# A change to a kernel

A Trainium2 kernel in raw Bass. Each change is traced through the code before it is run; then its result is given, and at the end why.

## The inputs

From the reference program:

~~~python
D_MODEL = 1024
BATCH = 1
SEQ = 512
DEPTH = 1
DEC_BATCH = 8
DEC_SEQ = 1
PAST_LEN = 4096
PAGE_SIZE = 128
HEAD_DIM = 64
ATTN_SCALE = HEAD_DIM ** -0.5
N_HEADS_A = 8
WIDTH_A = N_HEADS_A * HEAD_DIM
SB_BIAS_HI = -5.0
SB_BIAS_LO = -8.0
DILATED_GROUPS = ((128, 1), (512, 4), (2048, 16))
N_GROUPS_B = len(DILATED_GROUPS)
HEADS_PER_GROUP_B = 4
N_HEADS_B = N_GROUPS_B * HEADS_PER_GROUP_B
WIDTH_B = N_HEADS_B * HEAD_DIM
WIDTH_B_OUT = HEADS_PER_GROUP_B * HEAD_DIM
IN_WIDTH = 3 * WIDTH_A + 3 * WIDTH_B + 2 * D_MODEL
Q_BLOCK = 128
N_EXPERT_GROUPS = 4
EXPERTS_PER_GROUP = 8
N_EXPERTS = N_EXPERT_GROUPS * EXPERTS_PER_GROUP
D_EXPERT = 512
TOP_K_INNER = 2
RMS_EPS = 1e-6
kernel_name = "hybrid_stickbreak_dilated_hmoe_step"
~~~

The reference program's inputs, by name, type and shape:

~~~text
x_prompt: float32 [1, 512, 1024]
x_sample: float32 [8, 1, 1024]
cache_k_a: float32 [1, 320, 128, 8, 64]
cache_v_a: float32 [1, 320, 128, 8, 64]
page_table: int32 [8, 32]
cache_kv_b0: float32 [1, 8, 128, 2, 4, 64]
cache_kv_b1: float32 [1, 8, 512, 2, 4, 64]
cache_kv_b2: float32 [1, 8, 2048, 2, 4, 64]
g_attn: float32 [1, 1024]
w_in: float32 [1, 1024, 5888]
b_sb: float32 [1, 8]
w_br_a: float32 [1, 512, 1024]
w_br_b: float32 [1, 256, 1024]
w_o: float32 [1, 1024, 1024]
g_ffn: float32 [1, 1024]
w_group: float32 [1, 1024, 4]
b_group: float32 [1, 4]
w_expert: float32 [1, 1024, 32]
b_expert: float32 [1, 32]
w_gate_e: float32 [1, 32, 1024, 512]
w_up_e: float32 [1, 32, 1024, 512]
w_down_e: float32 [1, 32, 512, 1024]
g_final: float32 [1024]
~~~

## The kernel

This version passes the check below. Parts that the changes do not touch are left out, as marked.

~~~python
from contextlib import ExitStack
import numpy as np
import concourse.bass as bass
from concourse import mybir
F32 = mybir.dt.float32
F32R = mybir.dt.float32r
I32 = mybir.dt.int32
U32 = mybir.dt.uint32
ALU = mybir.AluOpType
ACT = mybir.ActivationFunctionType
AX = mybir.AxisListType.X
P = 128
D = 1024
KC = D // P
SEQ = 512
NB = SEQ // P
DEC = 8
TOK = SEQ + DEC
HD = 64
HA = 8
WA = HA * HD
SLOTS_B = 4
GROUPS = ((128, 1), (512, 4), (2048, 16))
NG = len(GROUPS)
HB = NG * SLOTS_B
WB = HB * HD
WBO = SLOTS_B * HD
# ... lines 28 to 33 left out
TILES = (3 * WA + 3 * WB) // P
GATE_TILES = 2 * D // P
QK_TILES = 2 * (WA + WB) // P
# ... lines 37 to 39 left out
EXPERTS = 32
E_GROUPS = 4
E_PER = EXPERTS // E_GROUPS
FF = 512
FC = FF // P
# ... lines 45 to 51 stand in the diff
OPEN = 1
NBLK = NB + 1
SLOPES = [[2.0 ** (-8.0 * (g * SLOTS_B + s + 1) / HB) for s in range(SLOTS_B)] for g in range(NG)]
def constants():
    p = np.arange(P)[:, None]
# ... lines 57 to 60 left out
    parts = {
        "ident": (p == f),
        "later_eq": (p >= f),
        "before": (p < f),
# ... lines 65 to 68 left out
        "ones": np.ones((P, P)),
        "own_head": (np.arange(WA)[None, :] // HD == p % HA),
        "iota": np.broadcast_to(np.arange(SLOT)[None, :], (P, SLOT)),
        "steps": np.broadcast_to(SLOT * (np.arange(TOK // SLOT)[None, :] + 1), (P, TOK // SLOT)),
        "pair0": (2 * t + 1) * (t < TOK),
        "pair1": (2 * t + 2) * (t < TOK),
        "token": (t + 1) * (t < TOK),
        "real": (t < TOK),
# ... lines 77 to 81 left out
        "row_bias": np.concatenate([-np.array(SLOPES[g])[None, :] * d * (P - p)
                                    for g, (_, d) in enumerate(GROUPS)], axis=1),
        "own_slot": (np.arange(WBO)[None, :] // HD == p % SLOTS_B),
# ... lines 85 to 95 left out
class Chain:
    def __init__(self, eng, sem):
        self.eng, self.sem, self.base, self.k = eng, sem, 0, 0
    def __call__(self, ins):
        self.k += 1
        ins.then_inc(self.sem, 1)
        self.eng.wait_ge(self.sem, self.base + self.k)
    def enter(self, i, per):
        self.before = self.base + self.k
        self.base, self.k = self.before + i * per, 0
    def leave(self, per, trips):
        assert self.k == per, (self.k, per)
        self.base, self.k = self.before + per * trips, 0
class Kernel:
    def __init__(self, nc, ctx, io, at):
        self.nc, self.ctx, self.io, self.at, self.sems = nc, ctx, io, at, []
    def sb(self, name, shape, dt=F32, ctx=None):
        return (ctx or self.ctx).enter_context(self.nc.sbuf_tensor(name, shape, dt))
    def ps(self, name, shape, ctx):
        return ctx.enter_context(self.nc.psum_tensor(name, shape, F32))
    def sem(self, name, ctx):
        sem = ctx.enter_context(self.nc.semaphore(name))
        self.sems.append(sem)
        return sem
    def pool_sem(self, name):
        return self.ctx.enter_context(self.nc.semaphore(name))
# ... lines 122 to 124 left out
    def const(self, name, rows=P):
        a, b = self.at[name]
        first, second = self.at["rel"][0], self.at["row_bias"][0]
        if b <= first:
            return self.consts[0:rows, a:b]
        if b <= second:
            return self.tables_b[0:rows, a - first:b - first]
        return self.tables_d[0:rows, a - second:b - second]
# ... lines 133 to 150 left out
def shift_pieces():
    out = []
    for g, (wlen, _) in enumerate(GROUPS):
# ... lines 154 to 158 left out
def shift(k, eng, pieces):
    for g, at, n in pieces:
        r = SHIFT_RUN if n % SHIFT_RUN == 0 else n
        v = lambda ap: ap.rearrange("b (n r) e -> n b (r e)", r=r)
        eng.dma_start(v(k.io[f"o_kvs{g}"][:, at:at + n, :]),
# ... lines 164 to 171 left out
def wa_of(k):
    return k.qk[:, 0:2 * WA // P, :].rearrange("p c n -> p (c n)")[:, 0:WA // P * D].rearrange("p (c n) -> p c n", n=D)
def wb_of(k):
    return k.scores[:].rearrange("p b h n -> p (b h n)").rearrange("p (c n) -> p c n", n=D)
def gate_of(k, a, b):
    flat = k.ring[:].rearrange("p s n -> p (s n)")
    at = (RING - GATES_FIRST) * ROWS_K * WA if b <= EARLY_TILES else -EARLY_TILES * 2 * TOK
    return flat[:, at + a * 2 * TOK:at + b * 2 * TOK].rearrange("p (c k n) -> p c k n", k=2, n=TOK)
def load_gates(k, sp, part):
    for what in range(2):
        a, b = ((0, EARLY_TILES), (EARLY_TILES, KC))[part]
        sp.dma_start(gate_of(k, a, b)[:, :, what], k.io["gates"].rearrange("p (k c) n -> p k c n", k=2)[:, what, a:b])\
            .then_inc(k.gates_in[part], 16)
def kv_b(k, b, g):
    i = b % (DEC // 2) * NG + g
    return k.qk[:, 2 * WA // P + 2 * (i // 2) + b // (DEC // 2), i % 2 * WBO:(i % 2 + 1) * WBO]
def load_samples_b(k, eng, what, samples, sem):
    for b in samples:
        for g, (_, d) in enumerate(GROUPS):
            eng.dma_start(kv_b(k, b, g), k.io[f"cache_kv_b{g}"][0, b].rearrange(
                "(n d) k h e -> n d k (h e)", d=d)[:, 0, what, :]).then_inc(sem, 16)
def prepare(k):
    nc = k.nc
    with ExitStack() as ctx:
        x = k.v_rows[:].rearrange("p b n -> p (b n)").rearrange("p (b n) -> p b n", n=D)
        junk = k.oT[:].rearrange("p c n -> p (c n)")[:, 0:D]
# ... lines 198 to 213 left out
        with nc.Block() as block:
# ... lines 215 to 242 left out
            def _(dve):
# ... lines 244 to 251 left out
                for b in range(NBLK):
                    r = rows_of(b)
                    dve.wait_ge(turned, b + 1)
                    dve.tensor_tensor(k.hT[:, :, b * P:b * P + r], tr[:, b % 2, :, 0:r],
                                      k.g_attn[:].unsqueeze(2).to_broadcast([P, KC, r]),
# ... lines 257 to 259 left out
                link(dve.tensor_tensor(page_f[:], page_f[:], k.const("page_of").unsqueeze(1).to_broadcast(
# ... lines 261 to 276 left out
def project(k):
    nc = k.nc
    H = TOK // 2
    N = TILES + GATE_TILES
    A = DEC * HA
    HEADS = (("q", 0, 4), ("k", 4, 8), ("v", 8, 12), ("q", 12, 18), ("k", 18, 24), ("v", 24, 30), ("gate", 30, N))
    kind = [what for what, a, b in HEADS for _ in range(a, b)]
    qk_at = {t: n for n, t in enumerate(t for t in range(N) if kind[t] in "qk")}
    with ExitStack() as ctx:
        w, w_in = k.w, k.w_in
        stage = k.sb("stage", [P, 2, TOK], ctx=ctx)
        krows = k.oT[:].rearrange("p c n -> p (c n)")[:, 0:NB * WB].rearrange("p (b n) -> p b n", b=NB)
        qrep = k.sb("q_rep", [P, DEC, WA], ctx=ctx)
# ... lines 290 to 292 left out
        rp = k.ps("rep_ps", [P, 512], ctx)
        flat = qrep[:].rearrange("p b n -> p (b n)")
        wt, run = flat[:, 0:A * PAGES], flat[:, A * PAGES:].rearrange("p (a r) -> p a r", r=ROWS_K)
        flat = k.oT[:].rearrange("p c n -> p (c n)")
# ... lines 297 to 307 left out
        def rows_at(t):
            if kind[t] == "k":
                return krows[:, :, (t - 4 if t < 8 else t - 18) * P:][:, :, 0:P]
            return k.v_rows[:, :, (t - 8 if t < 12 else t - 24 + WA // P) * P:][:, :, 0:P]
        def tile_of(t):
            return k.qk[:, qk_at[t], :] if t in qk_at else stage[:, t % 2, :]
        with nc.Block() as block:
            @block.sync
            def _(sp):
# ... lines 317 to 319 left out
                for m in range(2, N // 2):
# ... lines 321 to 324 left out
                    if m == 6:
                        sp.wait_ge(s["laid"], 8)
                        sp.dma_start(io["o_ka"].rearrange("(b p) n -> p b n", p=P), krows[:, :, 0:WA])\
                            .then_inc(k_out, 16)
                    if m == 8:
                        sp.wait_ge(s["laid"], 12)
                        sp.dma_start(io["o_va"].rearrange("(b p) n -> p b n", p=P), k.v_rows[:, :, 0:WA])\
                            .then_inc(v_out, 16)
                    if m == 14:
                        sp.wait_ge(s["laid"], 24)
                        for g in range(NG):
                            keep = min(GROUPS[g][0], SEQ) // P
                            sp.dma_start(io[f"o_kvp{g}"][:, 0:WBO].rearrange("(b p) n -> p b n", p=P),
                                         krows[:, NB - keep:NB, g * WBO:(g + 1) * WBO]).then_inc(k_out, 16)
                    if m == 17:
                        sp.wait_ge(s["laid"], 30)
                        for g in range(NG):
                            keep = min(GROUPS[g][0], SEQ) // P
                            sp.dma_start(io[f"o_kvp{g}"][:, WBO:2 * WBO].rearrange("(b p) n -> p b n", p=P),
                                         k.v_rows[:, NB - keep:NB, WA + g * WBO:WA + (g + 1) * WBO])\
                                .then_inc(v_out, 16)
                        sp.dma_start(io["o_kas"], k.samp[0:DEC, WA:2 * WA]).then_inc(k_out, 16)
                        sp.dma_start(io["o_vas"], k.samp[0:DEC, 2 * WA:3 * WA]).then_inc(v_out, 16)
                        for g, (wlen, _) in enumerate(GROUPS):
                            for c, sem in ((0, k_out), (1, v_out)):
                                at = 3 * WA + (1 + c) * WB + g * WBO
                                sp.dma_start(io[f"o_kvs{g}"][:, wlen - 1, c * WBO:(c + 1) * WBO],
                                             k.samp[0:DEC, at:at + WBO]).then_inc(sem, 16)
# ... lines 353 to 361 left out
            def _(pe):
                def turn(t):
# ... lines 364 to 370 left out
                    pe.transpose(ts[0:DEC, 0:P], tile_of(t)[:, SEQ:TOK],
                                 k.const("ident")).then_inc(s["turned"], 1)
                def later_keys():
                    pe.wait_ge(s["rep_laid"], DEC)
                    pe.wait_ge(s["totals"], 1)
                    pe.matmul(rp[:], k.const("later"), run[:, :, ROWS_K - 1], start=True, stop=False)
                    pe.matmul(rp[:], k.const("ones"), rest.rearrange("p a g -> p (a g)"), start=False,
                              stop=True).then_inc(s["later"], 1)
                for t in range(N):
# ... lines 380 to 386 left out
                    for half in range(2):
                        for c in range(KC):
                            last = pe.matmul(pp[:, j, half, 0:H], w[:, m % 2, c, j * P:(j + 1) * P],
                                             k.hT[:, c, half * H:(half + 1) * H], start=(c == 0), stop=(c == KC - 1))
# ... lines 391 to 393 left out
                    if 4 <= t < 4 + DEC:
# ... lines 395 to 399 left out
                        pe.matmul(rp[:], k.const("ident", DEC)[:, b:b + 1].to_broadcast([DEC, P]),
                                  k.samp[0:DEC, 0:WA], start=True, stop=True).then_inc(s["rep"], 1)
            @block.scalar
            def _(act):
                def keep(t):
# ... lines 405 to 412 left out
                    if kind[t] == "gate":
                        act.wait_ge(s["kept"], t + 1)
                        act.dma_start(io["gates"][:, t - TILES, :], stage[:, t % 2, :]).then_inc(gate_out[t % 2], 16)
# ... lines 416 to 423 left out
                for t in range(N):
# ... lines 425 to 427 left out
                    if 4 <= t < 4 + DEC:
                        b = t - 4
                        act.wait_ge(s["rep"], b + 1)
                        act.activation(qrep[:, b, :], rp[:], ACT.Copy).then_inc(s["rep_laid"], 1)
                    if t == N - 5:
# ... lines 433 to 435 left out
                        act.activation(wt, wt, ACT.Ln, bias=k.const("ones")[:, 0:1]).then_inc(s["logged"], 1)
# ... lines 437 to 488 left out
def attend(k):
# ... lines 490 to 515 left out
    with ExitStack() as ctx:
# ... lines 517 to 545 left out
        def used_all(eng, b):
            n = N_GROUPS + b * GROUPS_K + GROUPS_K - 1
            eng.wait_ge(k.ring_used[n % RING], n // RING + 1)
        with nc.Block() as block:
# ... lines 550 to 573 left out
            def _(pe):
# ... lines 575 to 623 left out
                def score_b(n, g):
# ... lines 625 to 628 left out
                    for i in range(2):
                        slot = 2 * j + i
# ... lines 631 to 645 left out
                def mix(n, lot):
                    if n < 0 or lot >= len(lots(n)):
                        return
                    j, qb = PAIRS[n]
                    if lot == 0:
                        if n + 2 < HA:
                            pe.wait_ge(s["z_kept"], n + 3)
                        else:
                            pe.wait_ge(s["less"], HA)
                        if n:
                            pe.wait_ge(s["y_kept"], n)
                    pe.wait_ge(s["laid"], lots_before[n] + lot + 1)
                    bl = blocks_of(qb)
                    for c, blk in enumerate(lots(n)[lot]):
                        g, kb = bl[blk]
                        for i in range(2):
                            at = WA + g * WBO + (2 * j + i) * HD
                            last = pe.matmul(mp[i * HD:(i + 1) * HD, :], k.v_rows[:, kb, at:at + HD],
                                             pt[:, (lots_before[n] + lot) % PT, c, i, :], start=(blk == 0),
                                             stop=(blk == len(bl) - 1))
                    last.then_inc(s["mixed"], 1)
# ... lines 667 to 715 left out
            def _(dve):
                def first(h):
# ... lines 718 to 728 left out
                        last = dve.tensor_tensor(soft[:, d], soft[:, d], k.const("before"), ALU.mult)
# ... lines 730 to 795 left out
            def _(act):
# ... lines 797 to 801 left out
                def softplus(h):
# ... lines 803 to 805 left out
                    act.activation(soft[:], soft[:], ACT.Ln, bias=k.const("ones")[:, 0:1]).then_inc(s["logged"], 1)
# ... lines 807 to 809 left out
                def keep_out(i):
                    act.wait_ge(s["o_made"], i + 1)
                    act.activation(k.oT[:, i, 0:SEQ], op[:], ACT.Copy).then_inc(s["o_kept"], 1)
                def keep_columns(b):
                    act.wait_ge(s["col_made"], b + 1)
                    act.activation(k.oT[:, 0:WA // P, SEQ + b], vp[:, 0:WA // P], ACT.Copy).then_inc(s["col_kept"], 1)
# ... lines 816 to 832 left out
                def keep_y(n):
                    j, qb = PAIRS[n]
                    act.wait_ge(s["mixed"], lots_before[n + 1])
                    act.activation(k.oT[:, WA // P + j, qb * P:(qb + 1) * P], mp, ACT.Copy).then_inc(s["y_kept"], 1)
# ... lines 837 to 864 left out
def merge(k):
    nc = k.nc
    BS = DEC * SLOTS_B
# ... lines 868 to 872 left out
    with ExitStack() as ctx:
# ... lines 874 to 900 left out
        ps = k.ps("mg_ps", [P, 8, 512], ctx)
# ... lines 902 to 908 left out
        with nc.Block() as block:
# ... lines 910 to 930 left out
            def _(pe):
                def replicate(b):
                    if b:
                        pe.wait_ge(s["rep_used"], b)
                    for c in range(2):
                        last = pe.matmul(ps[:, 6 + c, 0:HW], k.const("ident", DEC)[:, b:b + 1].to_broadcast([DEC, P]),
                                         k.samp[0:DEC, Q0 + c * HW:Q0 + (c + 1) * HW], start=True, stop=True)
                    last.then_inc(s["rep"], 1)
                def tile(t):
# ... lines 940 to 942 left out
                    for h in range(2):
                        for c in range(CA):
                            last = pe.matmul(ps[:, 2 * (t % 2) + h, 0:H], wa[:, c, n:n + P],
                                             k.oT[:, c, h * H:(h + 1) * H], start=(c == 0), stop=(c == CA - 1))
# ... lines 947 to 951 left out
                    for c in range(CB):
                        last = pe.matmul(ps[:, 4 + t % 2, :], wb[:, c, n:n + P], k.oT[:, CA + c, 0:SEQ],
# ... lines 954 to 983 left out
                def score_rows():
# ... lines 985 to 988 left out
                    for g in range(NG):
                        last = pe.matmul(ps[0:BS, 7, g:g + 1], dn[:, g].rearrange("p b s -> p (b s)"),
                                         k.const("ones", DEC)[:, 0:1], start=True, stop=True)
# ... lines 992 to 1000 left out
                def values():
                    pe.wait_ge(s["laid"], 1)
                    pe.wait_ge(s["values_in"], 16 * DEC * NG)
                    for g in range(NG):
                        pe.matmul(ps[0:BS, 6, 0:WBO], pn[:, g, :], k.samp[0:DEC, V0 + g * WBO:V0 + (g + 1) * WBO],
                                  start=(g == 0), stop=False)
                    for b0 in range(0, DEC, 4):
                        for g in range(NG):
                            for q in range(4):
                                last = pe.matmul(ps[q * BS:(q + 1) * BS, 6, 0:WBO], alone[:, b0 + q, g, :],
# ... lines 1011 to 1019 left out
                def samples_b():
                    pe.wait_ge(s["cols_kept"], 1)
                    for t in range(KC):
                        for c in range(CB):
                            last = pe.matmul(ps[:, 5, t * DEC:(t + 1) * DEC], wb[:, c, t * P:(t + 1) * P],
                                             k.oT[:, CA + c, SEQ:TOK], start=(c == 0), stop=(c == CB - 1))
# ... lines 1026 to 1062 left out
            def _(act):
# ... lines 1064 to 1073 left out
                def place(b):
                    r = rows_of(b)
                    act.wait_ge(s["h_turned"], b + 1)
                    act.activation(hT[:, :, b * P:b * P + r], ps[:, 2:4, :].rearrange("p a (c n) -> p (a c) n", n=P)[
                        :, :, 0:r], ACT.Copy).then_inc(s["placed"], 1)
# ... lines 1079 to 1085 left out
                place(0)
                place(1)
                norm(2)
                act.wait_ge(s["cols"], 1)
                act.activation(k.oT[:, CA:CA + CB, SEQ:TOK], ps[:, 7, 0:CB * DEC].rearrange("p (c b) -> p c b", b=DEC),
                               ACT.Copy).then_inc(s["cols_kept"], 1)
                place(2)
                norm(3)
                norm(4)
                place(3)
                place(4)
            @block.vector
            def _(dve):
                link = Chain(dve, own)
                def mix(t):
                    if t in (0, EARLY_TILES):
                        dve.wait_ge(k.gates_in[t // EARLY_TILES], 32)
                    dve.wait_ge(s["ya"], t + 1)
                    at = 2 * (t % 2)
                    dve.tensor_tensor(mixT[:, t, :].rearrange("p (h n) -> p h n", h=2),
                                      gate(t)[:, 0, :].rearrange("p (h n) -> p h n", h=2), ps[:, at:at + 2, 0:H],
                                      ALU.mult).then_inc(s["part_a"], 1)
                    dve.wait_ge(s["yb"], t + 1)
                    if t:
                        dve.wait_ge(s["mixed"], t)
                    dve.tensor_tensor(part, gate(t)[:, 1, 0:SEQ], ps[:, 4 + t % 2, :], ALU.mult)\
                        .then_inc(s["part_b"], 1)
                    dve.wait_ge(s["part_a"], t + 1)
                    dve.wait_ge(s["part_b"], t + 1)
                    dve.tensor_tensor(mixT[:, t, 0:SEQ], mixT[:, t, 0:SEQ], part, ALU.add).then_inc(s["mixed"], 1)
                def scores(b):
# ... lines 1117 to 1119 left out
                    for g in range(NG):
                        for c in range(2):
                            lo, hi = max(g * WBO, c * HW), min((g + 1) * WBO, (c + 1) * HW)
                            if lo < hi:
                                last = dve.tensor_tensor(prod[:, lo:hi], kv_b(k, b, g)[:, lo - g * WBO:hi - g * WBO],
# ... lines 1125 to 1146 left out
                link(dve.tensor_tensor(prod[0:DEC, :], k.samp[0:DEC, Q0:Q0 + WB], k.samp[0:DEC, K0:K0 + WB], ALU.mult))
                link(dve.tensor_reduce(sn[:].rearrange("p g s -> p (g s)"),
                                       prod[0:DEC, :].rearrange("p (n d) -> p n d", d=HD), axis=AX, op=ALU.add))
                for g in range(NG):
                    link(dve.tensor_tensor(dn[:, g], sn[:, g].unsqueeze(1).to_broadcast([DEC, DEC, SLOTS_B]),
                                           k.const("ident", DEC)[:, 0:DEC].unsqueeze(2).to_broadcast(
                                               [DEC, DEC, SLOTS_B]), ALU.mult))
                for t in range(KC):
                    if t >= 2:
                        scores(t - 2)
                    mix(t)
                for a, e in ((0, EARLY_TILES), (EARLY_TILES, KC)):
                    link(dve.tensor_copy(gate_s[:, a:e], gate_of(k, a, e)[:, :, 1, SEQ:TOK]))
# ... lines 1160 to 1165 left out
                for g in range(NG):
                    last = dve.scalar_tensor_tensor(
                        sc[:, g], sc[:, g], SCALE,
                        k.const("row_bias")[:, g * SLOTS_B:(g + 1) * SLOTS_B].unsqueeze(1).to_broadcast(
# ... lines 1170 to 1176 left out
                link(dve.tensor_scalar(pr[:, :, P:P + 1], ps[0:BS, 7, 0:NG].unsqueeze(2), SCALE, None, ALU.mult))
# ... lines 1178 to 1183 left out
                dve.tensor_tensor(xs[:], pr[:, :, P:P + 1].to_broadcast([BS, NG, DEC]),
                                  k.const("own_sample", BS).unsqueeze(1).to_broadcast([BS, NG, DEC]),
# ... lines 1186 to 1191 left out
                wide = [P, DEC, NG, BS]
                dve.tensor_tensor(alone[:], pt[:].unsqueeze(1).to_broadcast(wide),
                                  k.const("one_sample").rearrange("p (b n) -> p b n", b=DEC).unsqueeze(2)
                                  .to_broadcast(wide), ALU.mult).then_inc(s["laid"], 1)
                add(4)
                dve.wait_ge(s["values"], 1)
                dve.tensor_tensor(om[:], ps[:, 6, 0:WBO], k.const("own_slot"), ALU.mult).then_inc(s["own_kept"], 1)
# ... lines 1199 to 1204 left out
                dve.tensor_tensor(mixT[:, :, SEQ:TOK], mixT[:, :, SEQ:TOK], gate_s[:], ALU.add)\
# ... lines 1206 to 1213 left out
def route(k):
    nc = k.nc
    NR = E_GROUPS + EXPERTS
    MUL = TOK // SLOT
    BIG = 64.0
    done = k.done_semaphores()
    with ExitStack() as ctx:
# ... lines 1221 to 1235 left out
        both = small("both", EXPERTS)
        rank = small("rank", EXPERTS)
        tmp = small("tmp", EXPERTS)
        col = {n: small("col_" + n, 1) for n in ("rank", "full", "pos", "eid", "base", "slot", "some")}
        at_pos = [small(f"at_pos{n}", SLOT) for n in range(2)]
        at_slot = [small(f"at_slot{n}", 2 * ALL_SLOTS) for n in range(2)]
        cmp_ = k.sb("rt_cmp", [P, EXPERTS, MUL], ctx=ctx)
        more = k.sb("rt_more", [P, EXPERTS], ctx=ctx)
        upto = k.sb("rt_upto", [P, EXPERTS], ctx=ctx)
        base = k.sb("rt_base", [P, EXPERTS], ctx=ctx)
        which = k.sb("rt_which", [1, MORE, EXPERTS], ctx=ctx)
        eid = k.sb("rt_eid", [1, MORE], ctx=ctx)
        empty = k.sb("rt_empty", [SLOT, 2 * ALL_SLOTS], ctx=ctx)
        rp = k.ps("rt_rp", [P, 512], ctx)
        cp = k.ps("rt_cp", [P, 512], ctx)
        tp = k.ps("rt_tp", [P, 512], ctx)
        s = {n: k.sem("rt_" + n, ctx) for n in (
            "chosen", "exped", "ranks",
            "tables", "slots")}
        own = k.sem("rt_dve", ctx)
# ... lines 1256 to 1265 stand in the diff
                    pool.sem_clear(sem)
            @block.scalar
            def _(act):
                act.wait_ge(s["chosen"], 1)
                act.activation(eg[:], shifted[:], ACT.Exp).then_inc(s["exped"], 1)
                act.wait_ge(s["chosen"], 2)
                act.activation(e2[:], e2[:], ACT.Exp).then_inc(s["exped"], 1)
# ... lines 1273 to 1289 stand in the diff
                        n += 1
                last.then_inc(s["tables"], 1)
            @block.vector
            def _(dve):
                link = Chain(dve, own)
                tt = lambda o, a, b, op: link(dve.tensor_tensor(o, a, b, op))
                wide = lambda ap, n: ap.to_broadcast([P, NBLK, n])
                real = k.const("real").unsqueeze(2)
                iota = lambda n: k.const("iota")[:, 0:n].unsqueeze(1).to_broadcast([P, NBLK, n])
                def first_largest(vals, n, most, onehot):
                    link(dve.tensor_reduce(most[:], vals, axis=AX, op=ALU.max))
                    tt(pick[:, :, 0:n], vals, wide(most[:], n), ALU.is_equal)
                    link(dve.scalar_tensor_tensor(pick[:, :, 0:n], pick[:, :, 0:n], -BIG, iota(n), ALU.mult, ALU.add))
                    link(dve.tensor_reduce(low[:], pick[:, :, 0:n], axis=AX, op=ALU.min))
                    tt(onehot[:], pick[:, :, 0:n], wide(low[:], n), ALU.is_equal)
                first_largest(lg[:, :, 0:E_GROUPS], E_GROUPS, mx[0], oh_g)
                dve.tensor_tensor(shifted[:], lg[:, :, 0:E_GROUPS], wide(mx[0][:], E_GROUPS), ALU.subtract)\
                    .then_inc(s["chosen"], 1)
                flat = [P, NBLK, E_GROUPS, E_PER]
                tt(by_g[:], lg[:, :, E_GROUPS:NR].rearrange("p b (g e) -> p b g e", g=E_GROUPS),
                   oh_g[:].unsqueeze(3).to_broadcast(flat), ALU.mult)
# ... lines 1311 to 1315 left out
                for q in range(2):
                    tt(one[q][:], oh_g[:].unsqueeze(3).to_broadcast(flat),
                       oh_k[q][:].unsqueeze(2).to_broadcast(flat), ALU.mult)
                    f = one[q][:].rearrange("p b g e -> p b (g e)")
                    tt(f, f, wide(real, EXPERTS), ALU.mult)
                oh = [o[:].rearrange("p b g e -> p b (g e)") for o in one]
                dve.tensor_tensor(both[:], oh[0], oh[1], ALU.add).then_inc(s["chosen"], 1)
                dve.wait_ge(s["exped"], 2)
                link(dve.tensor_reduce(pg[:], eg[:], axis=AX, op=ALU.add))
                link(dve.reciprocal(pg[:], pg[:]))
                link(dve.tensor_scalar(col["some"][:], e2[:], 1.0, None, ALU.add))
                link(dve.reciprocal(col["some"][:], col["some"][:]))
                tt(k.gate[:, :, 0:1], pg[:], col["some"][:], ALU.mult)
                tt(k.gate[:, :, 1:2], k.gate[:, :, 0:1], e2[:], ALU.mult)
                dve.wait_ge(s["ranks"], 1)
                steps = k.const("steps")
                link(dve.tensor_copy(rank[:].rearrange("p b e -> p (b e)"), rp[:, 0:NBLK * EXPERTS]))
                tt(cmp_[:], cp[:, 0:EXPERTS].unsqueeze(2).to_broadcast([P, EXPERTS, MUL]),
                   steps.unsqueeze(1).to_broadcast([P, EXPERTS, MUL]), ALU.is_gt)
                link(dve.tensor_reduce(more[:], cmp_[:], axis=AX, op=ALU.add))
                link(dve.tensor_tensor_scan(upto[:], k.const("ones")[:, 0:EXPERTS], more[:], 0.0, ALU.mult, ALU.add))
                tt(base[:], upto[:], more[:], ALU.subtract)
                tt(which[:], upto[0:1, :].unsqueeze(1).to_broadcast([1, MORE, EXPERTS]),
                   k.const("iota", 1)[:, 0:MORE].unsqueeze(2).to_broadcast([1, MORE, EXPERTS]), ALU.is_le)
                link(dve.tensor_reduce(eid[:], which[:], axis=AX, op=ALU.add))
                link(dve.tensor_scalar(k.owner[:], eid[:], float(EXPERTS - 1), None, ALU.min))
                link(dve.tensor_copy(k.n_more[:], upto[0:1, EXPERTS - 1:EXPERTS]))
                for q in range(2):
                    def total(out, table):
                        tt(tmp[:], oh[q], table, ALU.mult)
# ... lines 1346 to 1348 left out
                    total(c["eid"], iota(EXPERTS))
                    total(c["base"], base[:].unsqueeze(1).to_broadcast([P, NBLK, EXPERTS]))
                    tt(pick[:], wide(c["rank"][:], MUL), steps.unsqueeze(1).to_broadcast([P, NBLK, MUL]), ALU.is_ge)
# ... lines 1352 to 1355 left out
                    tt(c["slot"][:], c["base"][:], c["full"][:], ALU.add)
                    tt(c["slot"][:], c["slot"][:], c["eid"][:], ALU.subtract)
                    link(dve.tensor_scalar(c["slot"][:], c["slot"][:], float(EXPERTS - 1), None, ALU.add))
                    tt(c["slot"][:], c["slot"][:], c["some"][:], ALU.mult)
                    tt(c["slot"][:], c["slot"][:], c["eid"][:], ALU.add)
                    tt(at_pos[q][:], iota(SLOT), wide(c["pos"][:], SLOT), ALU.is_equal)
                    sl = at_slot[q][:, :, 0:ALL_SLOTS]
# ... lines 1363 to 1370 stand in the diff
                link(dve.tensor_scalar(empty[:], v, 0.0, float(NONE), ALU.is_equal, ALU.mult))
                for n in range(2):
                    part = slice(n * ALL_SLOTS, (n + 1) * ALL_SLOTS)
                    link(dve.scalar_tensor_tensor(k.index[:, n, 0:ALL_SLOTS], v[:, part], -1.0, empty[:, part],
                                                  ALU.add, ALU.add))
def load_half(k, sp, slot, q, e):
    name, c = (("w_gate_e", KC), ("w_up_e", KC), ("w_down_e", FC))[q // 2]
# ... lines 1378 to 1384 stand in the diff
        raw, raw_in = k.raw, k.raw_in
        xg = k.sb("ex_xg", [SLOT, 2, D], ctx=ctx)
        xT = k.sb("ex_xT", [P, KC, SLOT], ctx=ctx)
        sg = k.sb("ex_sg", [SLOT, FF], ctx=ctx)
        hm = k.sb("ex_hm", [SLOT, FF], ctx=ctx)
# ... lines 1390 to 1398 left out
        x_in = [k.pool_sem(f"ex_x_in{j}") for j in range(2)]
        y_out = [k.pool_sem(f"ex_y_out{j}") for j in range(2)]
        from_laid = [k.sem(f"ex_from_laid{j}", ctx) for j in range(2)]
        used = [k.sem(f"ex_used{n}", ctx) for n in range(RING_W)]
        s = {n: k.sem("ex_" + n, ctx) for n in (
# ... lines 1404 to 1430 stand in the diff
                    for j in range(2):
# ... lines 1432 to 1465 stand in the diff
                    pool.dma_start(opened[:, j:j + 1], k.io["g_final"].unsqueeze(0)[:, 0:1]).then_inc(y_out[j], 16)
                def gather(j):
                    pool.indirect_dma_start(xg[:, j, :], None, k.io["h2"], bass.IndirectOffsetOnAxis(
                        ap=from_row[:, j, :], axis=0), bounds_check=TOK - 1, oob_is_err=False).then_inc(x_in[j], 16)
                def x_next(i, j):
                    pool.wait_ge(from_laid[j], i + 2)
# ... lines 1472 to 1478 stand in the diff
                    pool.sem_inc(go_pool, 1)
                    pool.indirect_dma_start(k.io["pairs"], bass.IndirectOffsetOnAxis(ap=to_row[:, j, :], axis=0),
                                            yg[:, j, :], None, bounds_check=2 * TOK - 1,
                                            oob_is_err=False).then_inc(y_out[j], 16)
# ... lines 1483 to 1486 left out
                passes(pool, none, down, x_next, none)
                for j in range(2):
                    pool.wait_ge(y_out[j], 16 * TRIPS + 16)
                    pool.wait_ge(x_in[j], 16 * (TRIPS + 1))
# ... lines 1491 to 1494 left out
                        pool.wait_ge(x_in[j], 16 * (ALL + 1))
            @block.scalar
            def _(act):
                def lay_x(e):
# ... lines 1499 to 1509 stand in the diff
                passes(act, gate_up, down, lambda i, j: lay_x(i * 2 + (j + 1)), none)
            @block.vector
            def _(dve):
                dve.sem_inc(s["h_made"], OPEN)
                def lay(dst, n, slot, j, sem):
                    dve.tensor_copy(dst[:, j, :], k.index[:, n, bass.ds(slot, 1)]).then_inc(sem, 1)
                def gate_up(i, j):
# ... lines 1517 to 1526 stand in the diff
                    lay(from_row, 1, i * 2 + (j + 2), j, from_laid[j])
                def mix(i, j):
                    dve.wait_ge(s["h_turned"], i * 2 + (j + 1) + OPEN)
                    dve.tensor_copy(hmT[:], hp[:, :, 0:SLOT]).then_inc(s["h_laid"], 1)
# ... lines 1531 to 1533 left out
                passes(dve, gate_up, down, x_next, mix)
            @block.tensor
            def _(pe):
                for sem in used:
                    pe.sem_inc(sem, OPEN)
                pe.sem_inc(s["h_turned"], OPEN)
                def turn(i, j):
                    pe.wait_ge(x_in[j], i * 16 + 16)
                    pe.sem_inc(go_pe, 1)
                    v = xg[:, j, :].rearrange("t (p c) -> t c p", c=KC)
                    for c in range(KC):
                        last = pe.transpose(xp[:, c, :], v[:, c, :], k.const("ident", SLOT)[:, 0:SLOT])
# ... lines 1546 to 1554 stand in the diff
                                at = SLOT * (1 - n)
                                last = pe.matmul(gp[at:at + SLOT, j], xT[:, c, :],
                                                 raw[:, slot, c1 * FF:(c1 + 1) * FF],
# ... lines 1558 to 1567 stand in the diff
                                o = c1 * D + h * 512
                                last = pe.matmul(yp[h * SLOT:(h + 1) * SLOT, j], hmT[:, c, :],
                                                 raw[:, slot, o:o + 512], start=(c == 0), stop=(c == FC - 1))
                        last.then_inc(used[slot], 1)
                def x_next(i, j):
                    turn(i + j, 1 - j)
                def mix(i, j):
                    pe.wait_ge(s["h_made"], i * 2 + (j + 1) + OPEN)
                    pe.sem_inc(go_pe, 1)
                    v = hm.rearrange("t (p c) -> t c p", c=FC)
                    for c in range(FC):
                        last = pe.transpose(hp[:, c, 0:SLOT], v[:, c, :], k.const("ident", SLOT)[:, 0:SLOT])
                    last.then_inc(s["h_turned"], 1)
                turn(0, 0)
                passes(pe, gate_up, down, x_next, mix)
def finish(k):
    nc = k.nc
    with ExitStack() as ctx:
# ... lines 1586 to 1648 left out
def outputs():
    out = [("o_y", (SEQ, D)), ("o_ys", (DEC, D)), ("o_ka", (SEQ, WA)), ("o_va", (SEQ, WA)),
           ("o_kas", (DEC, WA)), ("o_vas", (DEC, WA))]
    out += [(f"o_kvp{g}", (min(w, SEQ), 2 * WBO)) for g, (w, _) in enumerate(GROUPS)]
    out += [(f"o_kvs{g}", (DEC, w, 2 * WBO)) for g, (w, _) in enumerate(GROUPS)]
    return out
def build(nc, io, at, stop=99):
    with ExitStack() as ctx:
        k = Kernel(nc, ctx, io, at)
        k.consts = k.sb("consts_sb", [P, at["rel"][0]])
        k.g_attn = k.sb("g_attn_sb", [P, KC])
# ... lines 1660 to 1668 stand in the diff
        k.lg = k.sb("lg", [P, NBLK, E_GROUPS + EXPERTS])
        k.gate = k.sb("gate", [P, NBLK, 2])
        k.index = k.sb("index", [SLOT, 2, ALL_SLOTS + 2], U32)
# ... lines 1672 to 1677 stand in the diff
            k.ring_in = [k.sem(f"ring_in{n}", inner) for n in range(RING)]
            k.ring_used = [k.sem(f"ring_used{n}", inner) for n in range(RING)]
            k.keys_in = [k.sem(f"keys_in{n}", inner) for n in range(2)]
            k.gates_in = [k.sem(f"gates_in{n}", inner) for n in range(2)]
            k.wa_in, k.wb_in = k.sem("wa_in", inner), k.sem("wb_in", inner)
            with ExitStack() as projecting:
                k.hT = k.sb("hT", [P, KC, TOK], ctx=projecting)
                k.w = k.sb("w_slots", [P, 2, KC, 2 * P], ctx=projecting)
                k.w_in = [k.sem(f"w_in{j}", projecting) for j in range(2)]
                for f in steps[:2]:
                    f(k)
            with ExitStack() as attending:
                k.tables_b = k.sb("tables_b", [P, at["row_bias"][0] - at["rel"][0]], ctx=attending)
                for f in steps[2:3]:
# ... lines 1692 to 1702 stand in the diff
                @block.sync
                def _(sp):
                    sp.wait_ge(k.shifted, 16 * len(shift_pieces()))
def kernel(**inputs):
    import concourse.bacc as bacc
# ... lines 1708 to 1718 left out
    io["h2"] = nc.dram_tensor("h2_rows", (TOK, D), F32).ap()
    io["gates"] = nc.dram_tensor("gate_rows", (P, GATE_TILES, TOK), F32).ap()
    io["pairs"] = nc.dram_tensor("pair_rows", (2 * TOK, D), F32).ap()
# ... lines 1722 to 1725 left out
    return (g[0].reshape(1, SEQ, D), g[1].reshape(DEC, 1, D),
            g[2].reshape(1, 1, SEQ, HA, HD), g[3].reshape(1, 1, SEQ, HA, HD),
            g[4].reshape(1, DEC, 1, HA, HD), g[5].reshape(1, DEC, 1, HA, HD),
            *(g[6 + n].reshape(1, 1, min(w, SEQ), *kv) for n, (w, _) in enumerate(GROUPS)),
            *(g[9 + n].reshape(1, DEC, w, *kv) for n, (w, _) in enumerate(GROUPS)))
~~~

## The check

Each version is built for the chip and then run in the instruction-level simulator with its race detector on. The run must end, and the outputs must be finite and agree with the reference within bounds. A version can fail by a data race, a semaphore race, a deadlock, NaN or inf, wrong values, a read of memory that it has not written, or a refusal by the build. The simulator fills memory that was never written with NaN and refuses most reads of bytes that still belong to an earlier tile.

## Change 1, to the kernel above

~~~diff
--- before.py
+++ after.py
@@ -45,7 +45,8 @@
 SLOT = 64
 MORE = 16
 ALL_SLOTS = EXPERTS + MORE
-RING_W = 12
+SETS = 3
+RING_W = 6 * SETS
 HALF = KC // 2 * FF
 NONE = 1 << 20
 FAR = 1e30
@@ -1256,10 +1257,8 @@
         with nc.Block() as block:
             @block.sync
             def _(sp):
-                for n, slot in enumerate((0, 1, 2, 3, 6, 7, 8, 9)):
-                    load_half(k, sp, slot, (0, 2, 1, 3)[n % 4], n // 4)
-                for n in range(2):
-                    load_half(k, sp, 10 + n, 4 + n, 0)
+                for e in range(SETS):
+                    load_expert(k, sp, e, e)
             @block.gpsimd
             def _(pool):
                 for sem in done:
@@ -1273,17 +1272,19 @@
             @block.tensor
             def _(pe):
                 pe.wait_ge(s["chosen"], 3)
-                for b in range(NBLK):
-                    for b2 in range(b + 1):
-                        pe.matmul(rp[:, b * EXPERTS:(b + 1) * EXPERTS], k.const("before" if b2 == b else "ones"),
-                                  both[:, b2, :], start=(b2 == 0), stop=(b2 == b))
+                pe.matmul(rp[:, 0:NBLK * EXPERTS], k.const("before"), both[:].rearrange("p b e -> p (b e)"),
+                          start=True, stop=False, skip_group_check=True)
+                for b in range(NBLK - 1):
+                    pe.matmul(rp[:, (b + 1) * EXPERTS:NBLK * EXPERTS].rearrange("p (b e) -> p b e", e=EXPERTS),
+                              k.const("ones"), both[:, b:b + 1, :].to_broadcast([P, NBLK - 1 - b, EXPERTS]),
+                              start=False, stop=(b == NBLK - 2), skip_group_check=True)
                 for b in range(NBLK):
                     last = pe.matmul(cp[:, 0:EXPERTS], k.const("ones"), both[:, b, :], start=(b == 0),
                                      stop=(b == NBLK - 1))
                 last.then_inc(s["ranks"], 1)
-                pe.wait_ge(s["slots"], 1)
                 n = 0
                 for q in range(2):
+                    pe.wait_ge(s["slots"], q + 1)
                     for b in range(NBLK):
                         last = pe.matmul(tp[0:SLOT, 0:2 * ALL_SLOTS], at_pos[q][:, b, :], at_slot[q][:, b, :],
                                          start=(n == 0), stop=(n == 2 * NBLK - 1))
@@ -1363,8 +1364,8 @@
                     sl2 = at_slot[q][:, :, ALL_SLOTS:2 * ALL_SLOTS]
                     tt(sl, iota(ALL_SLOTS), wide(c["slot"][:], ALL_SLOTS), ALU.is_equal)
                     tt(sl2, sl, wide(k.const("token").unsqueeze(2), ALL_SLOTS), ALU.mult)
-                    tt(sl, sl, wide(k.const(f"pair{q}").unsqueeze(2), ALL_SLOTS), ALU.mult)
-                dve.sem_inc(s["slots"], 1)
+                    dve.tensor_tensor(sl, sl, wide(k.const(f"pair{q}").unsqueeze(2), ALL_SLOTS), ALU.mult)\
+                        .then_inc(s["slots"], 1)
                 dve.wait_ge(s["tables"], 1)
                 v = tp[0:SLOT, 0:2 * ALL_SLOTS]
                 link(dve.memset(k.index[:], NONE))
@@ -1378,7 +1379,12 @@
     rows = slice(q % 2 * c // 2, (q % 2 + 1) * c // 2)
     sp.dma_start(k.raw[:, slot].rearrange("p (c n) -> p c n", c=c // 2),
                  k.io[name][0, bass.ds(e, 1)].rearrange("a (p c) n -> p (a c) n", c=c)[:, rows])\
-        .then_inc(k.raw_in[slot // 2], 16)
+        .then_inc(k.raw_in[slot], 16)
+def load_expert(k, sp, which, e, free=None):
+    for n, q in enumerate((0, 2, 1, 3, 4, 5)):
+        if free is not None:
+            free(6 * which + n)
+        load_half(k, sp, 6 * which + n, q, e)
 def experts(k):
     nc = k.nc
     with ExitStack() as ctx:
@@ -1404,27 +1410,25 @@
             "cleared", "turned", "x_laid", "silu", "h_made", "h_turned", "h_laid", "y_high", "y_kept", "to_laid")}
         go_pe, go_pool = k.sem("ex_go_pe", ctx), k.sem("ex_go_pool", ctx)
         TRIPS, ALL = EXPERTS // 2, ALL_SLOTS // 2
-        def gu_slots(j):
-            return [6 * j + n for n in range(4)]
-        def down_slots(j):
-            return (10, 11) if j == 0 else (4, 5)
-        def fills(i, j, what):
-            return i + (0 if what == "down" and j == 1 else 1)
+        FILLS = [len(range(n, EXPERTS, SETS)) for n in range(2)]
+        assert FILLS[0] == FILLS[1]
+        def place(i, j):
+            if isinstance(i, int):
+                return (i * 2 + j) % SETS, (i * 2 + j) // SETS + 1
+            return j, i + (FILLS[0] - TRIPS + 1)
+        def gu_slots(which):
+            return [6 * which + n for n in range(4)]
+        def down_slots(which):
+            return [6 * which + n for n in (4, 5)]
         def passes(eng, gate_up, down, x_next, mix):
-            def pair(i, first):
-                gate_up(i, 0)
-                if not first:
-                    down(i - 1, 1, i)
-                x_next(i, 0)
-                mix(i, 0)
-                gate_up(i, 1)
-                down(i, 0, i + 1)
-                x_next(i, 1)
-                mix(i, 1)
-            pair(0, True)
-            with eng.Fori(1, TRIPS) as i:
-                pair(i, False)
-            down(TRIPS - 1, 1, TRIPS)
+            for i in range(TRIPS):
+                for j in range(2):
+                    gate_up(i, j)
+                    if i or j:
+                        down(i - (1 - j), 1 - j)
+                    x_next(i, j)
+                    mix(i, j)
+            down(TRIPS - 1, 1)
             n = eng.value_load(k.n_more[0:1, 0:1], min_val=0, max_val=MORE)
             with eng.If(n > 0):
                 with eng.Fori(TRIPS, ALL) as i:
@@ -1432,34 +1436,20 @@
                         gate_up(i, j)
                         x_next(i, j)
                         mix(i, j)
-                        down(i, j, i + 1)
+                        down(i, j)
         none = lambda *_: None
         with nc.Block() as block:
             @block.sync
             def _(sp):
-                def load_gu(i, j):
-                    for n, slot in enumerate(gu_slots(j)):
-                        sp.wait_ge(used[slot], i + OPEN)
-                        load_half(k, sp, slot, (0, 2, 1, 3)[n], i * 2 + j)
-                def load_down(i, j, before):
-                    for n, slot in enumerate(down_slots(j)):
-                        sp.wait_ge(used[slot], before + OPEN)
-                        load_half(k, sp, slot, 4 + n, i * 2 + j)
-                with sp.Fori(1, TRIPS) as i:
-                    load_gu(i, 0)
-                    load_down(i - 1, 1, i - 1)
-                    load_gu(i, 1)
-                    load_down(i, 0, i)
-                load_down(TRIPS - 1, 1, TRIPS - 1)
+                for e in range(SETS, EXPERTS):
+                    load_expert(k, sp, e % SETS, e, lambda slot: sp.wait_ge(used[slot], e // SETS + OPEN))
                 n = sp.value_load(k.n_more[0:1, 0:1], min_val=0, max_val=MORE)
                 with sp.If(n > 0):
                     with sp.Fori(TRIPS, ALL) as i:
                         for j in range(2):
                             e = sp.value_load(k.owner[0:1, bass.ds(i * 2 + (j - EXPERTS), 1)], min_val=0,
                                               max_val=EXPERTS - 1)
-                            for n, slot in enumerate((*gu_slots(j), *down_slots(j))):
-                                sp.wait_ge(used[slot], i + OPEN)
-                                load_half(k, sp, slot, (0, 2, 1, 3, 4, 5)[n], e)
+                            load_expert(k, sp, j, e, lambda slot: sp.wait_ge(used[slot], place(i, j)[1] - 1 + OPEN))
             @block.gpsimd
             def _(pool):
                 for j in range(2):
@@ -1472,7 +1462,7 @@
                     pool.wait_ge(s["turned"], i * 2 + (j + 1))
                     pool.sem_inc(go_pool, 1)
                     gather(j)
-                def down(i, j, fill):
+                def down(i, j):
                     pool.wait_ge(s["y_kept"], i * 2 + (j + 1))
                     pool.wait_ge(s["y_high"], i * 2 + (j + 1))
                     pool.wait_ge(s["to_laid"], i * 2 + (j + 1))
@@ -1499,11 +1489,13 @@
                     act.wait_ge(s["turned"], e + 1)
                     act.activation(xT[:], xp[:], ACT.Copy).then_inc(s["x_laid"], 1)
                 def gate_up(i, j):
-                    act.wait_ge(used[gu_slots(j)[3]], fills(i, j, "gu") + OPEN)
+                    which, fill = place(i, j)
+                    act.wait_ge(used[gu_slots(which)[3]], fill + OPEN)
                     act.wait_ge(s["h_made"], i * 2 + j + OPEN)
                     act.activation(sg[:], gp[SLOT:2 * SLOT, j], ACT.Silu).then_inc(s["silu"], 1)
-                def down(i, j, fill):
-                    act.wait_ge(used[down_slots(j)[1]], fill + OPEN)
+                def down(i, j):
+                    which, fill = place(i, j)
+                    act.wait_ge(used[down_slots(which)[1]], fill + OPEN)
                     act.wait_ge(y_out[j], i * 16 + 16)
                     act.activation(yg[:, j, 512:D], yp[SLOT:2 * SLOT, j], ACT.Copy).then_inc(s["y_high"], 1)
                 lay_x(0)
@@ -1517,10 +1509,11 @@
                     dve.wait_ge(s["silu"], i * 2 + (j + 1))
                     dve.wait_ge(s["h_turned"], i * 2 + j + OPEN)
                     dve.tensor_tensor(hm[:], sg[:], gp[0:SLOT, j], ALU.mult).then_inc(s["h_made"], 1)
-                def down(i, j, fill):
+                def down(i, j):
                     dve.wait_ge(y_out[j], i * 16 + 16)
                     lay(to_row, 0, i * 2 + j, j, s["to_laid"])
-                    dve.wait_ge(used[down_slots(j)[1]], fill + OPEN)
+                    which, fill = place(i, j)
+                    dve.wait_ge(used[down_slots(which)[1]], fill + OPEN)
                     dve.tensor_copy(yg[:, j, 0:512], yp[0:SLOT, j]).then_inc(s["y_kept"], 1)
                 def x_next(i, j):
                     dve.wait_ge(x_in[j], i * 16 + 16)
@@ -1546,9 +1539,11 @@
                     last.then_inc(s["turned"], 1)
                 def gate_up(i, j):
                     pe.wait_ge(s["x_laid"], i * 2 + (j + 1))
+                    which, fill = place(i, j)
                     for half in range(2):
-                        slots = gu_slots(j)[2 * half:2 * half + 2]
-                        pe.wait_ge(raw_in[slots[0] // 2], fills(i, j, "gu") * 32)
+                        slots = gu_slots(which)[2 * half:2 * half + 2]
+                        for slot in slots:
+                            pe.wait_ge(raw_in[slot], fill * 16)
                         for c1 in range(KC // 2):
                             c = half * (KC // 2) + c1
                             for n, slot in enumerate(slots):
@@ -1558,10 +1553,11 @@
                                                  start=(c == 0), stop=(c == KC - 1))
                                 if c1 == KC // 2 - 1:
                                     last.then_inc(used[slot], 1)
-                def down(i, j, fill):
+                def down(i, j):
                     pe.wait_ge(s["h_laid"], i * 2 + (j + 1))
-                    pe.wait_ge(raw_in[down_slots(j)[0] // 2], fill * 32)
-                    for half, slot in enumerate(down_slots(j)):
+                    which, fill = place(i, j)
+                    for half, slot in enumerate(down_slots(which)):
+                        pe.wait_ge(raw_in[slot], fill * 16)
                         for c1 in range(FC // 2):
                             c = half * (FC // 2) + c1
                             for h in range(2):
@@ -1660,9 +1656,8 @@
         k.b_sb = k.sb("b_sb_sb", [P, HA])
         k.run = k.sb("run_sb", [P, N_GROUPS], U32)
         k.shifted = ctx.enter_context(nc.semaphore("shifted"))
+        k.raw_in = [ctx.enter_context(nc.semaphore(f"raw_in{q}")) for q in range(RING_W)]
         steps = STEPS[:stop]
-        k.oT = k.sb("oT", [P, (WA + WBO) // P, TOK])
-        k.samp = k.sb("samp", [P, TILES * P])
         k.h2_out = ctx.enter_context(nc.semaphore("h2_out"))
         k.v_rows = k.sb("v_rows", [P, NB, WA + WB])
         k.x1 = k.v_rows[:].rearrange("p b n -> p (b n)").rearrange("p (b n) -> p b n", n=D)
@@ -1672,6 +1667,8 @@
         k.owner = k.sb("owner", [1, MORE], I32)
         k.n_more = k.sb("n_more", [1, 1], I32)
         with ExitStack() as inner:
+            k.oT = k.sb("oT", [P, (WA + WBO) // P, TOK], ctx=inner)
+            k.samp = k.sb("samp", [P, TILES * P], ctx=inner)
             k.qk = k.sb("qk", [P, QK_TILES, TOK], ctx=inner)
             k.scores = k.sb("scores", [P, DEC, HA, PAGES], ctx=inner)
             k.ring = k.sb("ring", [P, RING, ROWS_K * WA], ctx=inner)
@@ -1692,11 +1689,11 @@
                     f(k)
             for f in steps[3:4]:
                 f(k)
-        k.raw = k.sb("raw", [P, RING_W, HALF])
-        k.raw_in = [ctx.enter_context(nc.semaphore(f"raw_in{q}")) for q in range(RING_W // 2)]
-        for f in steps[4:5]:
-            f(k)
-        for f in steps[5:]:
+        with ExitStack() as channel:
+            k.raw = k.sb("raw", [P, RING_W, HALF], ctx=channel)
+            for f in steps[4:6]:
+                f(k)
+        for f in steps[6:]:
             f(k)
         if stop > 3:
             with nc.Block() as block:
~~~

### Trace

1. Hunks in order.
- Constants: `RING_W` goes from 12 to 18.
- Route sync: the preload becomes experts 0 to 2 into slots 0 to 17.
- Route PE: the rank sums in `rp` are regrouped, and the `slots` wait becomes per `q`.
- Route DVE: the last op of each `q` increments `slots`.
- `load_half`: one semaphore per slot. `load_expert` is new.
- Experts: `place` replaces `fills`, `gu_slots` and `down_slots` are changed, `passes` is unrolled, sync, ACT, DVE and PE take the new sets, and pool's `down` loses its `fill` argument.
- Build: `raw_in` is allocated earlier, `oT` and `samp` move into `inner`, and `raw` gets its own scope that closes before finish.

2. Space. A slot is HALF = 4*512 floats, 8192 B, so `raw` takes 18*8192 = 147456 B. `v_rows` is 4*1280*4 = 20480 B. Printed expert tiles: `xg` 8192, `xT` 2048, `sg` 2048, `hm` 2048. `yg` is at least [64,2,1024], 8192, and `hmT` 1024. Sum: 191488 B. The Trainium skill's SBUF page gives about 208 KiB usable (212992 B), so about 21 KB remain for `consts`, `lg` (720), `index` (400) and smalls. `consts` visibly holds a few 128-wide squares, `own_head` 512 and `iota` 64, about 5 KB. The full total cannot be formed, but the margin is not tight. Route replaces the expert tiles by `at_slot` 3840, `at_pos` 2560, `cmp_` 1024 and other smalls, and is smaller.

3. Scopes. `oT` and `samp` are used in prepare (`oT` only), project, attend and merge. These are steps[:4], all inside `inner`. `raw` is entered for steps[4:6], route and experts, and no printed finish line names it. The bodies of finish and parts of route and experts are left out. `raw` now starts at the old `inner` base, so it covers former `oT` and `samp`. Could an output DMA from `samp` still be in flight? `krows` lies in `oT`, which attend overwrites, so `k_out` had to be waited. The final waits for `v_out` and for `h2_out` are in lines left out, so nothing printed shows an unordered read there. How far `raw` and the route tiles now reach into merge's former tiles is likewise undecidable, since `RING` is not shown. This remains an open risk, not a finding.

4. `raw_in` is entered straight on ctx, not through `k.sem`, so it is not in `k.sems`. Its semaphores are also alive before `inner`'s, so no clear of `done` names them. That closes the question of a clear racing with a preload increment, at 12 more live semaphores.

5. Rank matmuls. The first matmul writes columns 0:160 of `rp` with start=True, with `before` on every block. Then b=0 adds `ones` times both[0] to columns 32:160 (4 blocks), b=1 to 64:160, b=2 to 96:160, b=3 to 128:160. Block 3 receives before*both[3] plus both[0], both[1] and both[2], the old sum. Is a bit cleared midway? Only one start is issued in this bank. The PSUM page says a start clears the bank's bits and sets those written, and later non-start matmuls add. All 160 columns were written first, so every later write adds. The output is 640 B, inside one bank. Shapes: output [128, 4-b, 32], moving [128, 4-b, 32] with a zero step in the middle dimension, a legal SBUF read from one partition start. Columns 0:32 never see stop=True. The same page says last_mm has no effect, and `skip_group_check=True` is given for this grouping. The read waits on `ranks`, attached to the last `cp` matmul; matmuls complete in order by the TensorE page. Closed.

6. `slots`. For q=0 the order on DVE is: `at_pos[0]` (linked), `sl` (linked), `sl2` (linked), then `sl` in place with the increment. Each linked op is waited on before the next is issued, so `slots` at 1 covers all three buffers. PE then reads `at_pos[0]` and `at_slot[0]` while DVE works on q=1. Does q=1 overwrite them? It writes `at_pos[1]`, `at_slot[1]`, `tmp`, `pick` and `col`; none is read by PE in its q=0 half. PE writes `tp`, and DVE at that time uses the SBUF copy `rank` and `base`. PE waits 2 before the q=1 half, and its start flag is only at n=0. DVE touches `tp` after `tables`. The chain count of `own` is unaffected, because the incrementing op bypasses both its increment and wait. Closed.

7. Load order. Per set, n = 0..5 loads q = 0, 2, 1, 3, 4, 5. PE half 0 takes slots 0 and 1 (gate low, up low), half 1 takes slots 2 and 3 (gate high, up high), and down takes 4 and 5. This matches the old meaning.

8. `place`, static part. e=0 gives (0,1), e=1 (1,1), e=2 (2,1), e=3 (0,2), e=16 (1,6), e=31 (1,11). PE waits `raw_in[slot]` at fill*16: for e=3, 32, made of preload 16 plus the reload 16. The reload waits `used` at 3//3+1 = 2, which is OPEN 1 plus the first use. Only one DMA per slot is therefore in flight, and 32 cannot be met by a partial mixture; the DMA page asks exactly for one semaphore per in-flight slot.

9. Dynamic part. FILLS = 11 and 11, so the fill is i-4. At i=16: fill 12, sets 0 and 1. Their last static uses are e=30 and e=31, fill 11, leaving `used` at 12. Sync waits 12-1+1 = 12. PE waits 192 after 11 loads plus this one. At i=17 the values are 13 and 208. Set 2 is untouched. Negative constants in register expressions were already used in `j - EXPERTS`. Closed.

10. Unrolled order. e=0: gate_up(0,0), no down, x_next, mix. e=1: gate_up(0,1), down(0,0). e=2: gate_up(1,0), then `down(i - (1 - j), 1 - j)` = down(0,1). e=31: down(15,0), and after the loop down(15,1). This is the old sequence on every engine, and x_next's counts (`i + j`, `1 - j`) are unchanged.

11. Can sync block PE? Sync fills expert e+3 as slots free: slots 4 and 5 wait for down(e), which PE reaches after gate_up(e+1). Expert e+1's weights were queued earlier. For e=0, gate_up(1) uses the preload. No cycle.

12. Can ACT's wait on `used[slot 3 of set]` be met only late, or `gp` be overwritten first? gp[j] is rewritten at e+2. PE cannot go beyond mix(e) before `h_made`, which follows ACT's `silu` and DVE's read. yp[j] is rewritten by down(e+2), which waits `h_laid` for e+2. That follows DVE's down(e+1), and via `silu` for e+2 follows ACT's down(e) copy. Closed.

13. Finish reuses `raw`'s bytes. The last loads (e=31, or the dynamic ones) are all awaited by PE's `raw_in` before its matmuls, and each block's engines finish first. Nothing outstanding writes there.

14. Weighing. Every printed count closes. The riskiest new access is the reload of slot 6*(e%3)+n during the run, closed by `sp.wait_ge(used[slot], e // SETS + OPEN)`. The residual risk is the enlarged `raw` over merge's former tiles, whose deciding lines are not printed. The forecast is that the version passes.

Verdict before the run: it passes the check (chance of passing: 77 in 100).

### Result

The version passed the check. It also gave the right result on a Trainium2 chip.

## Why change 1 passed

A near version produced NaN or inf:

~~~text
NonfiniteError: pair_rows has 245760 nan elements, 93.75%
~~~

From that version to this one:

~~~diff
--- before.py
+++ after.py
@@ -1249,4 +1249,5 @@
         empty = k.sb("rt_empty", [SLOT, 2 * ALL_SLOTS], ctx=ctx)
         rp = k.ps("rt_rp", [P, 512], ctx)
+        cp = k.ps("rt_cp", [P, 512], ctx)
         tp = k.ps("rt_tp", [P, 512], ctx)
         s = {n: k.sem("rt_" + n, ctx) for n in (
@@ -1272,13 +1273,13 @@
             def _(pe):
                 pe.wait_ge(s["chosen"], 3)
+                pe.matmul(rp[:, 0:NBLK * EXPERTS], k.const("before"), both[:].rearrange("p b e -> p (b e)"),
+                          start=True, stop=False, skip_group_check=True)
+                for b in range(NBLK - 1):
+                    pe.matmul(rp[:, (b + 1) * EXPERTS:NBLK * EXPERTS].rearrange("p (b e) -> p b e", e=EXPERTS),
+                              k.const("ones"), both[:, b:b + 1, :].to_broadcast([P, NBLK - 1 - b, EXPERTS]),
+                              start=False, stop=(b == NBLK - 2), skip_group_check=True)
                 for b in range(NBLK):
-                    pe.matmul(rp[:, (b + 1) * EXPERTS:(NBLK + 1) * EXPERTS].rearrange("p (b e) -> p b e", e=EXPERTS),
-                              k.const("ones"), both[:, b:b + 1, :].to_broadcast([P, NBLK - b, EXPERTS]),
-                              start=(b == 0), stop=(b == NBLK - 1), skip_group_check=True)
-                pe.matmul(rp[:, 0:EXPERTS], k.const("before"), both[:, 0, :], start=True, stop=True,
-                          skip_group_check=True)
-                last = pe.matmul(rp[:, EXPERTS:NBLK * EXPERTS], k.const("before"),
-                                 both[:, 1:NBLK, :].rearrange("p b e -> p (b e)"), start=False, stop=True,
-                                 skip_group_check=True)
+                    last = pe.matmul(cp[:, 0:EXPERTS], k.const("ones"), both[:, b, :], start=(b == 0),
+                                     stop=(b == NBLK - 1))
                 last.then_inc(s["ranks"], 1)
                 n = 0
@@ -1331,5 +1332,5 @@
                 steps = k.const("steps")
                 link(dve.tensor_copy(rank[:].rearrange("p b e -> p (b e)"), rp[:, 0:NBLK * EXPERTS]))
-                tt(cmp_[:], rp[:, NBLK * EXPERTS:(NBLK + 1) * EXPERTS].unsqueeze(2).to_broadcast([P, EXPERTS, MUL]),
+                tt(cmp_[:], cp[:, 0:EXPERTS].unsqueeze(2).to_broadcast([P, EXPERTS, MUL]),
                    steps.unsqueeze(1).to_broadcast([P, EXPERTS, MUL]), ALU.is_gt)
                 link(dve.tensor_reduce(more[:], cmp_[:], axis=AX, op=ALU.add))
~~~

The easiest place to break is the regrouped rank sum, because five matmuls now share one accumulation region in `rp`. The rule is from the Trainium skill's PSUM page: a matmul with the start flag clears the written bits of the whole 2 KiB bank in the quadrants it writes, and a later matmul without the flag overwrites wherever the bit is clear.

This version starts once, with `pe.matmul(rp[:, 0:NBLK * EXPERTS], k.const("before"), ... start=True`. It covers all 160 columns, and each `ones` matmul then adds inside them. Block 3 ends as `before` times block 3 plus `ones` times blocks 0, 1 and 2. The column totals go to `cp`.

The near version wrote the `ones` sums first, to columns 32:192. It then issued `pe.matmul(rp[:, 0:EXPERTS], k.const("before"), both[:, 0, :], start=True`, which cleared the bits of the bank. The last matmul, `start=False` on columns 32:160, therefore overwrote the earlier-block sums. The ranks of blocks 1 to 4 lost those sums, so tokens of one expert could collide on one position.

The collisions likely added up table entries into wrong row numbers, and rows of `pairs` stayed unwritten. That fits 245760 NaN elements, which is 240 rows of 1024. The message names only `pair_rows`, so this chain is inferred.

The trace in hindsight. Step 5 decided it: one start, all 160 columns written first, then adds.

Step 3 is false in "`raw` now starts at the old `inner` base". That base lay after `oT` (12480 B) and `samp` (15360 B); with both moved inside, `inner` and later `raw` begin 27840 B lower, which is why `raw` covers their bytes.

Step 4 is false in "at 12 more live semaphores". `raw_in` grows by 12, but all 18 are now live during `inner`, where there were none before. In experts, `used` adds 6 to the 12, again 18.

Steps 2 and 3 left the space total and the reuse of merge's former bytes open, resting on left-out lines. The result settles that it builds and that the checker saw no race there.

To carry over. When several matmuls are regrouped into one PSUM bank, list them in issue order and check that no start flag in the same quadrants follows a partial sum that a later matmul without the flag must still add to, even when the started columns are disjoint.
